# A change to a kernel

A Trainium2 kernel in Tile. Each change is traced through the code before it is run; then its result is given, and at the end why.

## The inputs

From the reference program:

~~~python
D_MODEL = 1024
BATCH = 1
SEQ = 1024
DEPTH = 1
HEAD_DIM = 64
A_HEADS = 8
A_KV_HEADS = 2
A_GROUP = A_HEADS // A_KV_HEADS
B_HEADS = 8
A_Q_W = A_HEADS * HEAD_DIM
A_KV_W = A_KV_HEADS * HEAD_DIM
B_W = B_HEADS * HEAD_DIM
MIX_W = A_Q_W + B_W
D_IN = A_Q_W + 2 * A_KV_W + 3 * B_W
WINDOW = 128
BLK = 128
ROPE_THETA = 500000.0
ROT_DIM = HEAD_DIM // 4
GRID_W = 64
NA_KH = 8
NA_KW = 16
D_FF = 2816
CONV_W = 3
EPS = 1e-6
kernel_name = "hybrid_window_gqa_neighbourhood_convffn"
_drawn_inputs = setup_inputs
def setup_inputs(seed: int = 0) -> dict:
    key = jax.random.key(seed)
    ks = jax.random.split(key, 16)
    f32 = jnp.float32
    nrm = lambda k, shape, s: jax.random.normal(k, shape, f32) * s
    return {
        "x": jax.random.normal(ks[0], (BATCH, SEQ, D_MODEL), f32),
        "norm_mix": 1.0 + nrm(ks[1], (DEPTH, D_MODEL), 0.02),
        "w_in": nrm(ks[2], (DEPTH, D_MODEL, D_IN), D_MODEL ** -0.5),
        "sink": nrm(ks[3], (DEPTH, A_HEADS), 0.5),
        "rpb": nrm(ks[4], (DEPTH, B_HEADS, 2 * NA_KH - 1, 2 * NA_KW - 1), 0.1),
        "norm_a": 1.0 + nrm(ks[5], (DEPTH, A_Q_W), 0.02),
        "norm_b": 1.0 + nrm(ks[6], (DEPTH, B_W), 0.02),
        "w_out": nrm(ks[7], (DEPTH, MIX_W, D_MODEL), MIX_W ** -0.5),
        "norm_ffn": 1.0 + nrm(ks[8], (DEPTH, D_MODEL), 0.02),
        "w_gate": nrm(ks[9], (DEPTH, D_MODEL, D_FF), D_MODEL ** -0.5),
        "w_up": nrm(ks[10], (DEPTH, D_MODEL, D_FF), D_MODEL ** -0.5),
        "conv_w": nrm(ks[11], (DEPTH, CONV_W, D_FF), CONV_W ** -0.5),
        "conv_b": nrm(ks[12], (DEPTH, D_FF), 0.02),
        "w_down": nrm(ks[13], (DEPTH, D_FF, D_MODEL), D_FF ** -0.5),
        "norm_final": 1.0 + nrm(ks[14], (D_MODEL,), 0.02),
    }
def setup_inputs(seed=0):
    import zlib
    import numpy as np
    out = dict(_drawn_inputs(seed))
    spreads = {}
    factors = {'sink': 8.0,
     'norm_a': 5.099,
     'norm_b': 5.049,
     'norm_ffn': 5.244,
     'conv_b': 7.326,
     'norm_final': 2.87}
    for name, (base, spread) in spreads.items():
        noise = np.random.default_rng([zlib.crc32(name.encode()), seed]).standard_normal(out[name].shape)
        drawn = base * np.exp(spread * noise) if base else spread * noise
        out[name] = __import__('jax').numpy.asarray(drawn.astype(out[name].dtype))
    for name, factor in factors.items():
        out[name] = (out[name] * factor).astype(out[name].dtype)
    return out
~~~

## The kernel

This version passes the check below. Parts that the changes do not touch are left out, as marked.

~~~python
from contextlib import ExitStack
import concourse.bass as bass
import concourse.tile as tile
# ... lines 4 to 9 stand in the diff
D, S, HD = 1024, 1024, 64
KT = D // 128
NB = S // 128
HALF = 512
ROT = 16
DFF = 2816
FT = DFF // 128
GROUP = 4
# ... lines 18 to 29 stand in the diff
RPB_W = 2 * KW - 1
RPB_LEN = RPB_W * (2 * ROWS - 1)
# ... lines 32 to 37 stand in the diff
    with ExitStack() as ctx:
        pool = lambda name, bufs, **kw: ctx.enter_context(tc.tile_pool(name=name, bufs=bufs, **kw))
        cpool = pool("const", 1)
        lpool = pool("long", 1)
        psum = pool("psum", 2, space=PSUM)
        attention_pools = ctx.enter_context(ExitStack())
        inner = lambda name, bufs: attention_pools.enter_context(tc.tile_pool(name=name, bufs=bufs))
        wpool = inner("weights", 3)
# ... lines 46 to 51 stand in the diff
        def tmp(name, dt=F32, n=S):
            return tpool.tile([128, n], dt, name=name, tag="t", padded_shape=[128, S + 2])
        def bank(name, tag):
            return psum.tile([128, HALF], F32, name=name, tag=tag)
        f32 = lambda ap: ap.bitcast(F32)
        tsl = lambda h: slice(h * HALF, (h + 1) * HALF)
        col = lambda c: par[:, c:c + 1]
        par = cpool.tile([128, C_END], F32, name="par")
        nc.scalar.dma_start(par[:, 0:C_SINK], small)
        ones = cpool.tile([128, 128], F32, name="ones")
# ... lines 62 to 67 stand in the diff
        ident = cst[:, K_ID:K_ID + 128]
        def load_x(k, parts=1):
            xt = big("xt", "op")
            n = S // parts
            for i in range(parts):
                nc.sync.dma_start(xt[:, i * n:(i + 1) * n], xT[k, :, i * n:(i + 1) * n])
            return xt
        head = [[wpool.tile([128, 4, 128], dt, name="w0", tag=tag, bufs=n) for dt, tag, n in ((F32, "raw", 2), (F32R, "whi", 3), (F32R, "wlo", 3))] for _ in range(2)]
        for ks in (slice(0, 1), slice(1, 4)):
            for m, (raw, _, _) in enumerate(head):
                nc.scalar.dma_start(raw[:, ks], w_in[m, :, ks, :])
        xts = [load_x(0, 2), load_x(1, 2)]
        ctx.enter_context(tc.manual_schedule(engines={mybir.EngineType.PE}))
        warm = cpool.tile([128, 1], F32, name="warm")
        nc.scalar.activation(warm, eps, AF.Square)
        warm_ps = psum.tile([128, HALF], F32, name="warm_ps", tag="pt")
        for _ in range(WARM):
            nc.tensor.matmul(warm_ps[:, 0:128], ones, ones, start=True, stop=True)
        mark = {}
        def behind(*names):
            stack = ExitStack()
            for n in names:
                stack.enter_context(tc.issue_after(mark[n].ins))
            return stack
        def fetch_w(src):
            raw = wpool.tile([128, 4, 128], F32, name="raw", tag="raw", bufs=2)
            nc.sync.dma_start(raw, src)
            return raw
# ... lines 96 to 102 stand in the diff
        def block(ps, w, x, h, first, last):
            nc.tensor.matmul(ps, w[0], x[0][:, tsl(h)], start=first, stop=False)
            nc.tensor.matmul(ps, w[0], x[1][:, tsl(h)], start=False, stop=False)
            nc.tensor.matmul(ps, w[1], x[0][:, tsl(h)], start=False, stop=last)
        def product(ps, ws, xs, h):
            for i, (w, x) in enumerate(zip(ws, xs, strict=True)):
                block(ps, w, x, h, i == 0, i == len(ws) - 1)
                yield
        def split_scaled(src, scale, name, tag):
            hi, lo = big(name + "h", tag, F32R), big(name + "l", tag, F32R)
            nc.scalar.activation(hi, src, AF.Copy, scale=scale)
            nc.vector.scalar_tensor_tensor(lo, src, scale, f32(hi[:, :]), op0=ALU.mult, op1=ALU.subtract)
            return hi, lo
        def split(src, name, tag):
            hi, lo = big(name + "h", tag, F32R), big(name + "l", tag, F32R)
# ... lines 118 to 131 stand in the diff
            return acc
        def inverse_power(sq, dim, tag):
            ps = bank("st", tag)
            for c in range(4):
                nc.tensor.transpose(ps[:, c * 128:(c + 1) * 128], sq[:, c * 128:(c + 1) * 128], ident)
            v = cpool.tile([128, 4], F32, name="v4", tag="v4", bufs=4)
            nc.vector.tensor_reduce(v, ps[:, :].rearrange("p (c w) -> p c w", w=128), axis=mybir.AxisListType.X, op=ALU.add)
            nc.vector.tensor_scalar(v, v, 1.0 / dim, EPS, op0=ALU.mult, op1=ALU.add)
            nc.gpsimd.tensor_tensor(v, v, minus_half, op=ALU.pow)
            return v
        def inverse_narrow(sqs, dim, tag, n=4):
            ps = bank("ss", tag)
            for i, sq in enumerate(sqs):
                for c in range(n):
                    nc.tensor.matmul(ps[:, c:c + 1], sq[:, c * 128:(c + 1) * 128], ones[:, 0:1], start=c == 0 and i == 0,
                                     stop=i == len(sqs) - 1, skip_group_check=True)
            v = cpool.tile([128, 4], F32, name="v4", tag="v4", bufs=4)
            nc.scalar.activation(v[:, 0:n], ps[:, 0:n], AF.Sqrt, bias=eps, scale=float(D) / dim)
            nc.vector.reciprocal(v[:, 0:n], v[:, 0:n])
            return v
        def widen(v, tag, n=4):
            wide = bank("sw", tag)
# ... lines 154 to 164 left out
        def rotate(t, n, order=()):
# ... lines 166 to 168 left out
            rows = lambda s: t[4 * s:n:8].rearrange("a (c w) -> a c w", w=128)
# ... lines 170 to 175 left out
            mark["turned"] = nc.vector.tensor_tensor(f[m], f[m], u[m], op=ALU.add)
# ... lines 177 to 179 left out
        def split_pair(t):
            a, b = big("q", "op", F32R), big("q", "op", F32R)
            nc.scalar.activation(a, t, AF.Copy, scale=-HD ** -0.5)
            lo = t[:, :].bitcast(F32R)
# ... lines 184 to 192 left out
                mark["low"] = nc.vector.scalar_tensor_tensor(x[lo], t[hi], -HD ** -0.5, f32(x[hi, :]), op0=ALU.mult, op1=ALU.subtract)
            return [a, b]
        def split_first_k(t):
            a, b = big("ka", "op", F32R), big("kb", "op", F32R)
            up, down = slice(0, 64), slice(64, 128)
            nc.scalar.activation(a[up], t[up], AF.Copy)
            nc.vector.tensor_tensor(b[up], t[up], f32(a[up, :]), op=ALU.subtract)
            nc.vector.tensor_tensor(a[down], t[up], f32(a[up, :]), op=ALU.subtract)
            nc.scalar.activation(b[down], t[up], AF.Copy)
            return a, b
        def split_qk(t):
            a, b, q = big("ka", "op", F32R), big("kb", "op", F32R), big("q", "op", F32R)
            by = cst[:, K_SCALE:K_SCALE + 1]
            for h in range(2):
                nc.scalar.activation(a[:, tsl(h)], t[:, tsl(h)], AF.Copy, scale=by)
                nc.vector.scalar_tensor_tensor(b[:, tsl(h)], t[:, tsl(h)], by, f32(a[:, tsl(h)]), op0=ALU.mult, op1=ALU.subtract)
# ... lines 209 to 213 left out
        def split_k(t, e):
            a, b = big("ka", "op", F32R), big("kb", "op", F32R)
            o = 64 - e
            nc.scalar.activation(a[e:e + 64], t[e:e + 64], AF.Copy)
            nc.sync.dma_start(f32(b[o:o + 64, :]), f32(a[e:e + 64, :]))
# ... lines 219 to 246 stand in the diff
            if i == 0:
                ka[g] = split_k(t, 0) if g else split_first_k(t)
# ... lines 249 to 338 stand in the diff
                o4 = st["o"][:, :].rearrange("p (j w) -> p j w", w=128)
                for e in range(2):
                    me, other = slice(64 * e, 64 * e + 64), slice(64 - 64 * e, 128 - 64 * e)
                    nc.scalar.activation(ot[me], o4[other, e::2, :], AF.Copy)
                    for i in range(2):
# ... lines 344 to 350 stand in the diff
            nc.sync.dma_start(raw, src)
            x = apool.tile([128, 5, 128], F32, name="xb", tag="xb")
            a = raw[:, 0:1]
            view = lambda d0, step, n: bass.AP(
                tensor=a.tensor, offset=a.offset + RAW_LEN - 1 - 8 * (d0 + 1),
                ap=[list(a.ap[0]), [-8 * step, n], [-RPB_W, ROWS], [-1, 8]])
            mk = cst[:, K_MB:K_MB + 640].rearrange("p (v r c) -> p v r c", r=ROWS, c=8)
            xv = x[:, :, :].rearrange("p v (r c) -> p v r c", c=8)
            nc.gpsimd.tensor_tensor(xv[:, 1:4], mk[:, 1:4], view(-1, 1, 3), op=ALU.subtract)
            nc.gpsimd.tensor_tensor(xv[:, 0::4], mk[:, 0::4], view(-1, 2, 2), op=ALU.subtract)
# ... lines 361 to 367 stand in the diff
            def q_step(b):
                def go():
                    if b == 0:
                        bias_of[h] = bias_of.pop(h, None) or bias_tiles(h)
                    if b == 4 and h < 7:
# ... lines 373 to 408 stand in the diff
                if mix[i] is None:
                    mix[i] = big("mixb", "mix")
                ot = apool.tile([128, HALF], F32, name="ot", tag="ot", bufs=1)
                w = lambda ap: ap.rearrange("p (b r c) -> p b r c", r=ROWS, c=8)
                o = st["o"][half]
                nc.scalar.activation(ot[me], o[other], AF.Copy)
# ... lines 415 to 422 stand in the diff
                self.m, self.grid = m, m >= 6
            def load(self):
                raw, self.raw = (fetch_w(w_in[self.m, :, k:k + 4, :]) for k in (0, 4))
                self.w = halve_w(raw)
            def load_rest(self):
                self.w += halve_w(self.raw)
            def run(self):
                self.t = tmp("t")
                if self.m < 17:
                    for h in range(2):
                        ps = bank("pj", "pj")
                        yield from product(ps, self.w, xg, h)
                        with tc.high_priority(offset=500), behind(*["low"] * (self.m == 3 and h == 1)):
                            evacuate(self.t, ps, h, self.grid)
                else:
                    ps = [bank("pj", "pj") for _ in range(2)]
                    for k in range(KT):
                        for h in range(2):
                            block(ps[h], self.w[k], xg[k], h, k == 0, k == KT - 1)
                            yield
                        if k % 2:
                            mg[k // 2] = split(mix[k // 2], "mg", "xg")
# ... lines 445 to 455 stand in the diff
            def load(self):
                self.w = load_w(w_out[self.d, :, 0:4, :])
            def load_rest(self):
                pass
            def run(self):
                d = self.d
                h1[d] = big("h1", "mix" if d < 4 else "op")
                xt = tmp("xr")
                nc.sync.dma_start(xt, xT[d])
                for h in range(2):
                    ps = bank("pj", "pj")
                    yield from product(ps, self.w, mg[0:4], h)
                    with tc.high_priority(offset=500):
                        nc.vector.tensor_tensor(h1[d][:, tsl(h)], ps, xt[:, tsl(h)], op=ALU.add)
            def post(self):
                pass
        xg, first = [None] * KT, [Project(0), Project(1)]
        def split_x(k, h):
            g = col(C_NMIX + k)
            hi, lo = (t[:, tsl(h)] for t in xg[k])
# ... lines 476 to 489 left out
        for p, (_, hi, lo) in zip(first, head):
# ... lines 491 to 499 left out
        nsink = cpool.tile([128, 8], F32, name="nsink")
# ... lines 501 to 518 left out
        raw, hi, lo = big("raw3", "mix"), big("whi3", "mix", F32R), big("wlo3", "mix", F32R)
# ... lines 520 to 525 left out
        for _ in product(ps3[0], third.w, xg, 0):
# ... lines 527 to 530 left out
        for _ in range(3):
            next(rest3)
        for h in range(2):
            nc.scalar.activation(rstd1[:, tsl(h)], widen(vs1[h], "pt"), AF.Copy)
        for p, ps in zip(first, banks):
# ... lines 536 to 538 left out
            if p is first[0]:
                jobs[1].load()
                jobs[1].load_rest()
        for _ in rest3:
            pass
        for p in first:
            with tc.high_priority(offset=400), behind(*["turned"] * p.m):
                turn(p.m, p.t)
        for h in range(2):
            evacuate(third.t, ps3[h], h, False)
        with tc.high_priority(offset=400):
            with behind("turned"):
                turn(third.m, third.t)
# ... lines 552 to 571 stand in the diff
                    break
# ... lines 573 to 580 stand in the diff
                if i + 2 < len(jobs):
                    with behind(*["stack"] * (i == 1)):
                        jobs[i + 2].load()
                for n, _ in enumerate(job.run()):
                    yield True
                    if i == 0:
# ... lines 587 to 590 left out
                        continue
# ... lines 592 to 596 left out
                if i == 0:
                    with behind("stack", "copied"):
                        jobs[2].load_rest()
                    with behind("weights", "weights low"):
                        make_stacks(third)
                if isinstance(job, Project):
                    waiting.append(job)
                while len(waiting) > 2:
                    settle(0)
# ... lines 606 to 612 stand in the diff
            if h == 0:
                live["op"] += 1
                norm["a"] = big("rstda", "op")
            nc.scalar.activation(norm["a"][:, tsl(h)], widen(norm["v", h], "pt"), AF.Copy)
# ... lines 617 to 630 stand in the diff
        units = []
        for g in range(2):
            for b in range(NB):
                q, t = unit_window(g, b)
                units.append((q, t, [3 * g, 3 * g + 1, 3 * g + 2] if b == 0 else [], 0, 1))
# ... lines 636 to 641 stand in the diff
        for u, (q, t, need, kind, ahead) in enumerate(units):
            flat.append((q, t, need, kind))
        debt = 0.0
        def start(u):
            return [(flat[u][2], s) for s in flat[u][0]]
        order = []
        queue_q = [(u, s) for u in range(len(flat)) for s in flat[u][0]]
        qpos = 0
        def q_until(u, limit):
            nonlocal qpos
            res = []
            while qpos < len(queue_q) and queue_q[qpos][0] <= u and len(res) < limit:
                res.append(queue_q[qpos])
                qpos += 1
            return res
        def run_q(items):
            for u, s in items:
                while any(m not in done for m in flat[u][2]):
                    assert next(filler)
                s()
        sums = {}
# ... lines 663 to 673 stand in the diff
            run_q([item])
        fill(FILL1 - 8)
        for u in range(len(flat)):
            q, t, need, kind = flat[u]
# ... lines 678 to 712 stand in the diff
            nc.sync.dma_start(raw, w_out[d, :, 4:8, :])
            t = big("wo", "op", F32R)[:, :].rearrange("p (s j c) -> p s j c", s=2, c=128)
            nc.scalar.activation(t[:, 0], raw, AF.Copy)
            nc.vector.tensor_tensor(t[:, 1], raw, f32(t[:, 0]), op=ALU.subtract)
            return [(t[:, 0, j, :], t[:, 1, j, :]) for j in range(4)]
        fill(5)
        with tc.high_priority(offset=500):
            vb2 = [inverse_power(last[:, tsl(h)], 512, "pt") for h in range(2)]
        fill(4)
        mg[4:8] = [(big("mgh", "xg", F32R), big("mgl", "xg", F32R)) for _ in range(4)]
        for h in range(2):
            wide = widen(vb2[h], "pt")
# ... lines 725 to 731 stand in the diff
                wo = [load_wo(d, wpool) for d in range(2)]
                fill(3)
        while next(filler, None) is not None:
            pass
# ... lines 736 to 738 left out
        spilled = [dram.tile([128, S], F32, name="h1d", tag=f"h1d{d}") for d in range(KT)]
        half = lambda name: fpool.tile([128, HALF], F32, name=name, tag="tt", bufs=6)
        def split_w(src, n):
            pad = [128, 4, 128]
            hi = fpool.tile([128, n, 128], F32R, name="whi", tag="wh", bufs=9, padded_shape=pad)
            lo = fpool.tile([128, n, 128], F32R, name="wlo", tag="wl", bufs=9, padded_shape=pad)
            nc.scalar.activation(hi, src, AF.Copy)
            nc.vector.tensor_tensor(lo, src, f32(hi[:, :, :]), op=ALU.subtract)
            return [(hi[:, j, :], lo[:, j, :]) for j in range(n)]
        def load_raw(src, n):
            raw = fpool.tile([128, n, 128], F32, name="raw", tag="raw", bufs=3, padded_shape=[128, KT, 128])
            nc.sync.dma_start(raw, src)
# ... lines 751 to 764 left out
        at = lambda k, h: h1[k][:, tsl(h)]
        def settle_out():
# ... lines 767 to 769 left out
            s2 = half("s2")
# ... lines 771 to 777 left out
        def pure(f):
            raw = load_raw(w_gate[f], KT)
# ... lines 780 to 802 left out
        for h in range(2):
            for d in range(KT):
# ... lines 805 to 817 left out
                if h == 1 and d == 2:
                    wide = widen(v, "pt")
# ... lines 820 to 824 left out
        class Weights:
            def __init__(self, f):
                self.f = f
                self.steps = [self.load, self.w11, self.w12, self.s1, self.s2, self.s4, self.s3, self.a22]
# ... lines 829 to 840 left out
            def s2(self):
# ... lines 842 to 856 left out
        class Gated:
            def __init__(self, f, y="o", z="s"):
                self.f, self.tags, self.gs = f, (y, z), None
# ... lines 860 to 905 left out
        X, first_of = {}, {}
# ... lines 907 to 911 left out
        def sums(unit):
# ... lines 913 to 928 left out
        wide = widen(v, "pt")
# ... lines 930 to 972 left out
        NP = KT // 2
        PARTS = [(0, 4), (4, 4), (8, 3)]
        PRODUCTS = [("11", "11"), ("12", "21"), ("s1", "t1"), ("s2", "t2"), ("s4", "22"), ("s3", "t3"), ("22", "t4")]
# ... lines 976 to 983 left out
        def down_raw(p, j, c):
            f, n = PARTS[c]
            if p == len(PRODUCTS) - 1:
# ... lines 987 to 989 left out
                raw = last_raw[-1][:, i % 2:i % 2 + 1, 0:n]
            else:
                raw = fpool.tile([128, 2, n, 128], F32, name="raw", tag="raw", bufs=3, padded_shape=[128, 2, 4, 128])
            of = {"11": (0, 0), "12": (0, 1), "21": (1, 0), "22": (1, 1)}
            parts = {"s1": ("21", "22"), "s2": ("11",), "s4": ("12",), "s3": ("11", "21")}.get(PRODUCTS[p][0], (PRODUCTS[p][0],))
# ... lines 995 to 998 left out
        def down_weights(p, j, c):
            name, (f, n) = PRODUCTS[p][0], PARTS[c]
            raw = raws.pop((p, j, c))
            src = raw[:, 0]
            if name[0] == "s":
                if name == "s1":
                    at_tile, k0 = (j, 4 * c) if c < 2 else (NP + j // 2, 4 * (j % 2))
                    if at_tile not in sum_tiles:
                        sum_tiles[at_tile] = big("sum", "op")[:, :].rearrange("p (k c) -> p k c", c=128)
                    kept[j, c] = sum_tiles[at_tile][:, k0:k0 + n]
                src = kept.get((j, c), src)
                if name == "s3":
                    src = fpool.tile([128, 4, 128], F32, name="ws", tag="tt", bufs=6)[:, 0:n]
# ... lines 1012 to 1020 left out
        def x_split(p, k):
            t = xraw.pop((p, k))
            hi, lo = t[:, 0:HALF], t[:, HALF:S]
# ... lines 1024 to 1034 left out
        pend, owed = None, [units[1], units[3]]
        for i, f in enumerate(FO[HEAD:]):
# ... lines 1037 to 1079 left out
            pend = u
# ... lines 1081 to 1091 left out
        sq, todo, vs = {}, [], {}
        whole, quarters = slice(0, HALF), (slice(0, HALF // 2), slice(HALF // 2, HALF))
        at_res = lambda d, h, cols: res[d][:, h * HALF + cols.start:h * HALF + cols.stop]
        def add(d, h, ps, cols=whole):
            x = at_res(d, h, cols)
            nc.vector.tensor_tensor(x, ps[:, cols], x, op=ALU.add)
        def square(d, h):
            s2 = half("s2")
# ... lines 1100 to 1107 left out
        def finish(h, v, cols=whole, split=False):
            n = (cols.stop - cols.start) // 128
            wide, again = widen(v, "pt", n), widen(v, "pt", n)
# ... lines 1111 to 1119 left out
        def leave(p, j, ps):
            lo, hi = j, j + NP
            if p == 0:
                mark["kept"] = nc.scalar.activation(c_at(j), ps, AF.Copy)
            else:
                d, h = {1: (lo, 0), 2: (hi, 1), 3: (lo, 1), 4: (lo, 1), 5: (hi, 1), 6: (hi, 0)}[p]
                add(d, h, ps)
                if p in (1, 4, 5, 6):
                    square(d, h)
        def leave_quarter(j, ps, cols):
            x = at_res(j + NP, 0, cols)
            add(j + NP, 0, ps, cols)
            s2 = parts[cols.start, j] = half("s2")[:, cols]
# ... lines 1133 to 1174 left out
        parts = {}
        for k, cols in enumerate(quarters):
# ... lines 1177 to 1196 left out
def _column_order():
    import numpy as np
    a, order = np.arange(64), np.array(_ROT_ORDER)
    tiles = []
# ... lines 1201 to 1203 left out
    for hp in range(4):
# ... lines 1205 to 1208 left out
def _constants():
# ... lines 1210 to 1219 left out
    rows = (rk >= r0) & (rk < r0 + KH)
# ... lines 1221 to 1230 left out
def _layout(inputs):
    import numpy as np
    g = {n: np.asarray(a) for n, a in inputs.items()}
    cols = lambda v: v.reshape(-1, 128).T
# ... lines 1235 to 1255 left out
def kernel(**inputs):
# ... lines 1257 to 1261 left out
    for name, a in _layout(inputs).items():
        arrays[f"in_{name}_dram"] = a
        args.append(nc.dram_tensor(f"in_{name}_dram", a.shape, mybir.dt.from_np(a.dtype), kind="ExternalInput").ap())
    args.append(nc.dram_tensor("out_0_dram", (KT, 128, S), F32, kind="ExternalOutput").ap())
# ... lines 1266 to 1270 left out
~~~

## The check

Each version is built for the chip and then run in the instruction-level simulator with its race detector on. The run must end, and the outputs must be finite and agree with the reference within bounds. A version can fail by a data race, a semaphore race, a deadlock, NaN or inf, wrong values, a read of memory that it has not written, or a refusal by the build. The simulator fills memory that was never written with NaN and refuses most reads of bytes that still belong to an earlier tile. Tile gives a tile its slot at its first write; tiles of one tag take their slots in the order in which the code first writes them, while other ready work may be reordered; a deadlock over slots is found when the kernel is built.

## Change 1, to the kernel above

~~~diff
--- before.py
+++ after.py
@@ -4,6 +4,8 @@
 from concourse import mybir
 F32 = mybir.dt.float32
 F32R = mybir.dt.float32r
+F16 = mybir.dt.float16
+I32 = mybir.dt.int32
 AF = mybir.ActivationFunctionType
 ALU = mybir.AluOpType
 PSUM = bass.MemoryType.PSUM
@@ -18,12 +20,12 @@
 EPS = 1e-6
 MASKED = 1e30
 LAG, LATE = 3, 13
-VGAP = 3
 FILL0, FILL1 = 22, 12
-RATES = [43, 50, 21, 21, 21, 21, 13, 19, 20, 17]
-SPARE = (3, 6)
-AHEAD = 2
-EVA = (1, 3, 5, 8)
+RATES = [43, 54, 23, 23, 22, 22, 18, 16, 13, 12]
+AHEAD = 4
+TURNED, PS, HLS, SPARE_A, SHARE, LOWS = 4, 4, 2, (2, 5), 4, 1
+LEAD = 3
+SPARE_B = [(1, 3), (1, 3), (3,), ()]
 WARM = 8
 REST = 11
 ROWS, GW, KH, KW = 16, 64, 8, 16
@@ -32,6 +34,7 @@
 RAW_LEN = RPB_W * (ROWS - 1) + 24
 C_NMIX, C_NFFN, C_NFIN, C_NA, C_NB, C_CW, C_CB, C_SINK = 0, 8, 16, 24, 28, 32, 98, 120
 C_END = 128
+V_TOP, P_TOP, TINY = 2.0 ** 14, 2.0 ** 15, 1e-30
 K_ID, K_MA, K_MB, K_SCALE, K_END = 0, 128, 512, 1152, 1153
 def hybrid_layer(tc, xT, w_in, w_out, w_gate, w_up, w_down, small, sink, rpb, consts, rope, out):
     nc = tc.nc
@@ -46,6 +49,7 @@
         tpool = inner("temps", 3)
         apool = inner("att", 2)
         spool = inner("stats", 6)
+        vpool = inner("values", 4)
         slots = {"xg": 16, "op": 14, "mix": 8, "rstd": 1}
         def big(name, tag, dt=F32):
             return lpool.tile([128, S], dt, name=name, tag=tag, bufs=slots[tag])
@@ -62,6 +66,8 @@
         nc.gpsimd.memset(ones, 1.0 / D)
         eps = cpool.tile([128, 1], F32, name="eps")
         nc.gpsimd.memset(eps, EPS)
+        p_top = cpool.tile([128, 1], F32, name="p_top")
+        nc.gpsimd.memset(p_top, P_TOP)
         minus_half = cpool.tile([128, 4], F32, name="minus_half")
         nc.gpsimd.memset(minus_half, -0.5)
         cst = cpool.tile([128, K_END], F32, name="cst")
@@ -96,7 +102,7 @@
         def halve_w(raw):
             hi, lo = (wpool.tile([128, 4, 128], F32R, name=n, tag=n) for n in ("whi", "wlo"))
             mark["weights"] = nc.scalar.activation(hi, raw, AF.Copy)
-            mark["weights low"] = nc.vector.tensor_tensor(lo, raw, f32(hi[:, :, :]), op=ALU.subtract)
+            mark["weights low"] = (nc.gpsimd if LOWS and mark.get("attention") else nc.vector).tensor_tensor(lo, raw, f32(hi[:, :, :]), op=ALU.subtract)
             return [(hi[:, j, :], lo[:, j, :]) for j in range(4)]
         def load_w(src):
             return halve_w(fetch_w(src))
@@ -118,14 +124,14 @@
             nc.scalar.activation(hi, src, AF.Copy)
             nc.vector.tensor_tensor(lo, src, f32(hi[:, :]), op=ALU.subtract)
             return hi, lo
-        def squares(tiles, halves=1):
+        def squares(tiles, halves=1, scales=None):
             acc = None
             n = S // halves
-            for t in tiles:
+            for k, t in enumerate(tiles):
                 s2 = tmp("sq")
                 for i in range(halves):
                     cols = slice(i * n, (i + 1) * n)
-                    nc.scalar.activation(s2[:, cols], t[:, cols], AF.Square)
+                    nc.scalar.activation(s2[:, cols], t[:, cols], AF.Square, scale=scales[k] if scales else 1.0)
                     if acc is not None:
                         nc.vector.tensor_tensor(s2[:, cols], s2[:, cols], acc[:, cols], op=ALU.add)
                 acc = s2
@@ -219,28 +225,43 @@
             nc.vector.tensor_tensor(b[e:e + 64], t[e:e + 64], f32(a[e:e + 64, :]), op=ALU.subtract)
             nc.sync.dma_start(f32(a[o:o + 64, :]), f32(b[e:e + 64, :]))
             return a, b
-        def split_v(t, halves):
-            v = [big("v", "op", F32R) for _ in halves]
-            return [x[:, :].rearrange("p (c w) -> p c w", w=128) for x in v], [lambda g=g: value_half(t, halves, v, g) for g in range(2)]
-        def value_half(t, halves, v, g):
-            if True:
-                ps = bank("vt", "pt")
-                for c in range(4):
-                    nc.tensor.transpose(ps[:, c * 128:(c + 1) * 128], t[:, (4 * g + c) * 128:(4 * g + c + 1) * 128], ident)
-                for i, e in enumerate(halves):
-                    src = ps[:, :].rearrange("p (c w) -> p c w", w=128)[:, :, e * 64:e * 64 + 64]
-                    dst = v[i][:, :].rearrange("p (c w) -> p c w", w=128)[:, 4 * g:4 * g + 4]
-                    with tc.high_priority(offset=60):
-                        mark["value"] = nc.scalar.activation(dst[:, :, 0:64], src, AF.Copy)
-                        nc.vector.tensor_tensor(dst[:, :, 64:128], src, f32(dst[:, :, 0:64]), op=ALU.subtract)
+        both = []
+        gains, ups = cpool.tile([128, 8], F32, name="gains"), [None] * 8
+        def scaled_gain(i, up, c):
+            ups[i] = up
+            nc.gpsimd.tensor_tensor(gains[:, i:i + 1], col(c), up, op=ALU.mult)
+        def split_v(t, rows):
+            n = rows.stop - rows.start
+            top, down = (vpool.tile([128, 1], F32, name=x, tag=x) for x in ("top", "down"))
+            up = cpool.tile([128, 1], F32, name="up", tag="up", bufs=6)
+            nc.vector.tensor_reduce(top[rows], t[rows, :], axis=mybir.AxisListType.X, op=ALU.max, apply_absolute_value=True)
+            nc.vector.tensor_scalar(top[rows], top[rows], TINY, None, op0=ALU.max)
+            nc.vector.tensor_scalar(top[rows].bitcast(I32), top[rows].bitcast(I32), 0x7F800000, None, op0=ALU.bitwise_and)
+            nc.vector.reciprocal(down[rows], top[rows])
+            nc.vector.tensor_scalar(down[rows], down[rows], V_TOP, None, op0=ALU.mult)
+            nc.vector.tensor_scalar(up[rows], top[rows], 1.0 / (V_TOP * P_TOP), None, op0=ALU.mult)
+            if n == 64:
+                nc.gpsimd.tensor_copy(up[0:64], up[rows])
+            flat = tpool.tile([128, 2 * S], F16, name="vhl", tag="t", padded_shape=[128, 2 * S + 4])
+            hl = flat[:, :].rearrange("p (c s w) -> p c s w", s=2, w=128)
+            if n == 128 or not both:
+                both.append(big("v", "op").bitcast(F16)[:, :].rearrange("p (e c s w) -> p e c s w", c=NB, s=2, w=64))
+            v = both[-1] if n == 128 else both[0][:, len(va):len(va) + 1]
+            src = t[rows, :].rearrange("p (c w) -> p c w", w=128)
+            mark["value"] = nc.scalar.activation(hl[rows, :, 0], src, AF.Copy, scale=down[rows])
+            nc.vector.scalar_tensor_tensor(hl[rows, :, 1], src, down[rows], hl[rows, :, 0], op0=ALU.mult, op1=ALU.subtract)
+            for i, k in enumerate(range(rows.start, rows.stop, 64)):
+                nc.sync.dma_start(v[:, i].rearrange("p c s w -> p (c s) w"), flat[k:k + 64], transpose=True)
+            return [v[:, i].rearrange("p c s w -> p c (s w)") for i in range(n // 64)], up
         qa, ka, va, qb, kb, vb = {}, {}, {}, {}, {}, {}
         mix = [None] * 8
         def turn(m, t):
             g, i = divmod(m, 3)
             if i == 0:
-                (va[g],), parts = split_v(t, (1,))
-                for part in parts:
-                    part()
+                (v,), up = split_v(t, slice(64, 128))
+                va[g] = v
+                for i in range(2):
+                    scaled_gain(2 * g + i, up, C_NA + 2 * g + i)
             rotate(t, 64 if i == 0 else 128, ["back"] * (m in (1, 2)))
         def stacks(m, t):
             g, i = divmod(m, 3)
@@ -249,90 +270,93 @@
             else:
                 qa[g, i - 1] = split_pair(t) if g else split_first(t)
         def post(m, t):
-            rest = None
             if m < 6:
                 turn(m, t)
                 stacks(m, t)
             else:
                 hp, i = divmod(m - 6, 3)
                 if i == 0:
-                    (vb[2 * hp], vb[2 * hp + 1]), (begin, rest) = split_v(t, (0, 1))
-                    begin()
+                    v, up = split_v(t, slice(0, 128))
+                    for e in range(2):
+                        vb[2 * hp + e] = v[e]
+                    scaled_gain(4 + hp, up, C_NB + hp)
                 else:
                     h = 2 * hp + i - 1
                     qb[h], kb[h] = split_qk(t)
-            return rest
         def near(b):
             return [c for c in (b - 1, b, b + 1) if 0 <= c < NB]
         def scores(q, k, b):
             cs = near(b)
             n = 128 * len(cs)
-            ps = bank("s", "s")
+            turns_of["s"] += 1
+            ps = bank("s", ("s", "pt")[turns_of["s"] % 2])
             qs = q[:, b * 128:(b + 1) * 128]
             for i in range(2):
                 nc.tensor.matmul(ps[:, 0:n], qs, k[i][:, cs[0] * 128:cs[0] * 128 + n], start=i == 0, stop=i == 1)
             return ps, n
-        pairs = [0]
-        def pair_tile(spare=False):
-            pairs[0] += 1
-            if spare and pairs[0] % 7 in SPARE:
-                return lpool.tile([128, 2, 386], F32, name="p", tag="mix", bufs=slots["mix"], padded_shape=[128, 2, 512])
-            return apool.tile([128, 2, 386], F32, name="p", tag="p", bufs=5)
-        def softmax(st, j, ps, n, bias, nsink=None):
-            w = lambda ap: ap.rearrange("p (c w) -> p c w", w=128)
-            p = st["p"]
-            with tc.high_priority(offset=50):
-                nm = spool.tile([128, 1], F32, name="nm")
-                if j == 0:
-                    st["sm"], st["n"] = spool.tile([128, 2], F32, name="sm"), [n, n]
-                sm, st["n"][j] = st["sm"], n
-                if nsink is not None and j == 0:
-                    nc.gpsimd.tensor_copy(p[:, 0:2, n:n + 1], nsink.rearrange("p (j o) -> p j o", o=1))
-                nc.vector.tensor_tensor_reduce(
-                    out=w(p[:, j, 0:n]), in0=w(ps[:, 0:n]), in1=bias, scale=1.0, scalar=3e38 if nsink is None else nsink[:, j:j + 1],
-                    op0=ALU.add, op1=ALU.min, accum_out=nm)
-                e = n if nsink is None else n + 1
-                nc.scalar.activation(p[:, j, 0:e], p[:, j, 0:e], AF.Exp, bias=nm, scale=-1.0, accum_out=sm[:, j:j + 1])
-                if j == 1:
+        turns_of = {"s": 0, "p": 0, "r": 0}
+        apart = lambda ap: ap.rearrange("p (c w) -> p c w", w=128)
+        stage = []
+        def staged():
+            if not stage:
+                t = big("stage", "op").bitcast(F16)
+                stage.extend(apool.tile([128, 3, 2, 128], F16, name="hl", tag=f"hl{i}", bufs=1) for i in range(HLS))
+                stage.extend(t[:, 768 * i:768 * i + 768].rearrange("p (c s w) -> p c s w", s=2, w=128) for i in range(2))
+            stage.append(stage.pop(0))
+            return stage[-1]
+        class Rows:
+            def __init__(self, spare=False):
+                pool, at = (lpool, dict(tag="mix", bufs=slots["mix"], padded_shape=[128, 2 * S])) if spare else (apool, dict(tag="turned", bufs=TURNED))
+                self.tile = pool.tile([128, 1536], F16, name="turned", **at)[:, :].rearrange("p (b i s q) -> p b i s q", i=3, s=2, q=128)
+            def softmax(self, j, ps, n, bias, nsink=None, skip=0):
+                c = n // 128
+                with tc.high_priority(offset=50):
+                    p = apool.tile([128, 386], F32, name="p", tag="p", bufs=PS)
+                    nm, sm = (spool.tile([128, 1], F32, name=x) for x in ("nm", "sm"))
+                    if nsink is not None:
+                        nc.gpsimd.tensor_copy(p[:, n:n + 1], nsink)
+                    nc.vector.tensor_tensor_reduce(
+                        out=apart(p[:, 0:n]), in0=apart(ps[:, 0:n]), in1=bias, scale=1.0, scalar=3e38 if nsink is None else nsink,
+                        op0=ALU.add, op1=ALU.min, accum_out=nm)
+                    e = n if nsink is None else n + 1
+                    nc.scalar.activation(p[:, 0:e], p[:, 0:e], AF.Exp, bias=nm, scale=-1.0, accum_out=sm)
                     nc.vector.reciprocal(sm, sm)
-                    for i, m in enumerate(st["n"]):
-                        nc.gpsimd.tensor_scalar(p[:, i, 0:m], p[:, i, 0:m], sm[:, i:i + 1], 1.0, op0=ALU.mult, op1=ALU.mult)
-        def split_pt(ps, n):
-            ph = apool.tile([128, HALF], F32R, name="ph", tag="ph")
-            pl = apool.tile([128, HALF], F32R, name="pl", tag="pl")
-            with tc.high_priority(offset=60):
-                nc.scalar.activation(ph[:, 0:n], ps[:, 0:n], AF.Copy)
-                nc.vector.tensor_tensor(pl[:, 0:n], ps[:, 0:n], f32(ph[:, 0:n]), op=ALU.subtract)
-            return ph, pl
+                    hl, x = staged(), apart(p[:, 0:n])
+                    hi, lo = (hl[:, 0:c, s] for s in range(2))
+                    turns_of["r"] += 1
+                    if (turns_of["r"] * SHARE) % 8 < SHARE:
+                        nc.gpsimd.tensor_scalar(x, x, sm, P_TOP, op0=ALU.mult, op1=ALU.mult)
+                        nc.scalar.activation(hi, x, AF.Copy)
+                        nc.gpsimd.tensor_tensor(lo, x, hi, op=ALU.subtract)
+                    else:
+                        nc.vector.tensor_scalar(sm, sm, P_TOP, None, op0=ALU.mult)
+                        nc.scalar.activation(hi, x, AF.Copy, scale=sm)
+                        nc.vector.scalar_tensor_tensor(lo, x, sm, hi, op0=ALU.mult, op1=ALU.subtract)
+                    nc.sync.dma_start(self.tile[:, j, skip:skip + c].rearrange("p i s q -> p (i s) q"), hl[:, 0:c], transpose=True)
         def unit_window(g, b):
             cs, n = near(b), 128 * len(near(b))
-            ps4 = [None] * 4
             mask = cst[:, K_MA:K_MA + 384].rearrange("p (c w) -> p c w", w=128)
             mask = mask[:, cs[0] - b + 1:cs[-1] - b + 2]
             st = {}
             def q_step(j):
                 def go():
                     if j % 2 == 0:
-                        st["p"] = pair_tile(True)
+                        turns_of["p"] += 1
+                        st[j // 2] = Rows(turns_of["p"] % 6 in SPARE_A)
                     ps, _ = scores(qa[g, j // 2][j % 2], ka[g], b)
-                    softmax(st, j % 2, ps, n, mask, nsink[:, 4 * g + j - j % 2:4 * g + j - j % 2 + 2])
-                    ps4[j] = st["p"][:, j % 2, :]
+                    st[j // 2].softmax(j % 2, ps, n, mask, nsink[:, 4 * g + j:4 * g + j + 1], cs[0] - b + 1)
                 return go
-            def t_step(i):
+            def v_step(i):
                 def go():
                     if i == 0:
                         st["o"] = bank("o", "o")
-                    pt = bank("pt", "pt")
-                    for j in range(4):
-                        nc.tensor.transpose(pt[:, j * 128:(j + 1) * 128], ps4[j][:, i * 128:(i + 1) * 128], ident)
-                    ph, pl = split_pt(pt, HALF)
-                    def v_step():
-                        o, v = st["o"], va[g]
-                        nc.tensor.matmul(o, v[:, cs[i], :], ph, start=i == 0, stop=False)
-                        nc.tensor.matmul(o, v[:, cs[i], :], pl, start=False, stop=i == len(cs) - 1)
-                        if i == len(cs) - 1:
-                            leave()
-                    return v_step
+                    v = va[g]
+                    for k in range(2):
+                        for s in range(2):
+                            nc.tensor.matmul(st["o"][:, 256 * k:256 * k + 256], v[:, cs[i]], st[k].tile[:, :, cs[i] - b + 1, s], start=i == 0 and s + k == 0,
+                                             stop=s == 1 and i == len(cs) - 1, skip_group_check=True)
+                    if i == len(cs) - 1:
+                        leave()
                 return go
             def leave():
                 ot = apool.tile([128, 2, 128], F32, name="ot", tag="ot", bufs=1, padded_shape=[128, 4, 128])
@@ -344,7 +368,7 @@
                         if mix[2 * g + i] is None:
                             mix[2 * g + i] = big("mixa", "mix")
                         nc.vector.tensor_tensor(mix[2 * g + i][me, b * 128:(b + 1) * 128], o4[me, e + 2 * i, :], ot[me, i, :], op=ALU.add)
-            return [q_step(j) for j in range(4)], [t_step(i) for i in range(len(cs))]
+            return [q_step(j) for j in range(4)], [v_step(i) for i in range(len(cs))]
         def bias_tiles(h):
             raw = apool.tile([128, RAW_LEN], F32, name="rr", tag="rr", bufs=1)
             src = bass.AP(tensor=rpb.tensor, offset=rpb.offset + h * RPB_LEN, ap=[[RPB_W, ROWS], [1, 8], [1, RAW_LEN]])
@@ -361,7 +385,6 @@
             return x
         bias_of = {}
         def units_grid(h):
-            ps4 = [None] * NB
             st = {"begun": [False, False]}
             e = 64 * (h % 2)
             me, other = slice(e, e + 64), slice(64 - e, 128 - e)
@@ -373,36 +396,32 @@
                         bias_of[h + 1] = bias_tiles(h + 1)
                     x = bias_of[h]
                     if b % 2 == 0:
-                        st["p"] = pair_tile()
+                        st[b // 2] = Rows(b // 2 in SPARE_B[h // 2])
                     sel = slice(2, 5, 2) if b == 0 else slice(0, 3, 2) if b == NB - 1 else slice(1, 4)
                     ps, n = scores(qb[h], kb[h], b)
-                    softmax(st, b % 2, ps, n, x[:, sel, :])
-                    ps4[b] = st["p"][:, b % 2, :]
+                    st[b // 2].softmax(b % 2, ps, n, x[:, sel, :], None, int(b == 0))
                 return go
-            def t_step(c):
+            def v_step(c):
                 def go():
                     if c == 0:
                         st["o"] = [bank("o", "o") for _ in range(2)]
-                    bs = near(c)
-                    pt = bank("pt", "pt")
-                    for i, b in enumerate(bs):
-                        at = near(b).index(c) * 128
-                        nc.tensor.transpose(pt[:, i * 128:(i + 1) * 128], ps4[b][:, at:at + 128], ident)
-                    ph, pl = split_pt(pt, 128 * len(bs))
-                    def v_step():
-                        for half in range(2):
-                            inb = [b for b in bs if b // 4 == half]
-                            if not inb:
-                                continue
-                            lo, hi = (inb[0] - bs[0]) * 128, (inb[-1] - bs[0] + 1) * 128
-                            dst = st["o"][half][:, (inb[0] % 4) * 128:(inb[-1] % 4 + 1) * 128]
-                            final = c == (4 if half == 0 else NB - 1)
-                            nc.tensor.matmul(dst, vb[h][:, c, :], ph[:, lo:hi], start=not st["begun"][half], stop=False, skip_group_check=True)
-                            nc.tensor.matmul(dst, vb[h][:, c, :], pl[:, lo:hi], start=False, stop=final, skip_group_check=True)
-                            st["begun"][half] = True
-                            if final:
-                                leave(half)
-                    return v_step
+                    for half in range(2):
+                        inb = [b for b in near(c) if b // 4 == half]
+                        if not inb:
+                            continue
+                        final = c == (4 if half == 0 else NB - 1)
+                        pairs = sorted({b // 2 for b in inb})
+                        for k in pairs:
+                            mine = [b for b in inb if b // 2 == k]
+                            dst = st["o"][half][:, (mine[0] % 4) * 128:(mine[-1] % 4 + 1) * 128]
+                            runs = st[k].tile[:, :, :, :, :].rearrange("p b i s q -> p (b i) s q")
+                            k0 = 3 * (mine[0] % 2) + c - mine[0] + 1
+                            for s in range(2):
+                                nc.tensor.matmul(dst, vb[h][:, c], runs[:, k0:k0 + 2 * len(mine) - 1:2, s], start=not st["begun"][half],
+                                                 stop=final and s == 1, skip_group_check=True)
+                                st["begun"][half] = True
+                        if final:
+                            leave(half)
                 return go
             def leave(half):
                 i = 4 + h // 2
@@ -415,8 +434,8 @@
                 dst = mix[i][me, :].rearrange("p (r b c) -> p b r c", b=NB, c=8)[:, 4 * half:4 * half + 4]
                 nc.vector.tensor_tensor(dst, w(o[me, :]), w(ot[me, :]), op=ALU.add)
             chunks = [[0], [1, 2], [3, 4], [5, 6, 7]]
-            return [([q_step(2 * i), q_step(2 * i + 1)], [t_step(c) for c in chunks[i]]) for i in range(4)]
-        done, later = set(), []
+            return [([q_step(2 * i), q_step(2 * i + 1)], [v_step(c) for c in chunks[i]]) for i in range(4)]
+        done = set()
         mg, h1, norm = [None] * 8, [None] * KT, {}
         class Project:
             def __init__(self, m):
@@ -445,11 +464,8 @@
                     for h in range(2):
                         evacuate(self.t, ps[h], h, self.grid)
             def post(self):
-                rest = post(self.m, self.t)
-                if rest is None:
-                    done.add(self.m)
-                else:
-                    later.append([VGAP, rest, self.m])
+                post(self.m, self.t)
+                done.add(self.m)
         class OutA:
             def __init__(self, d):
                 self.d = d
@@ -552,20 +568,13 @@
             with behind("value"):
                 nc.scalar.activation(warm, eps, AF.Exp)
         live = {"op": 0}
-        needs = lambda m: 2 if m < 6 and m % 3 else 2 if m >= 6 and m % 3 == 0 else 3
+        needs = lambda m: 2 if m < 6 else 3 if m % 3 else 1
         waiting = []
         def make_stacks(job):
             with tc.high_priority(offset=400):
                 stacks(job.m, job.t)
             done.add(job.m)
         def settle(age):
-            if later:
-                later[0][0] -= 1
-                if later[0][0] > 0:
-                    return
-                _, last_half, m = later.pop(0)
-                last_half()
-                done.add(m)
             while waiting and (len(waiting) > 1 or age >= (LATE if waiting[0].m == 3 else LAG)):
                 m = waiting[0].m
                 if live["op"] + needs(m) > slots["op"]:
@@ -573,8 +582,6 @@
                 live["op"] += needs(m)
                 with behind(*["stack", "low"] * (m == 3)):
                     waiting.pop(0).post()
-                if later:
-                    return
         aux = {}
         def rest():
             for i, job in enumerate(jobs[1:]):
@@ -606,7 +613,7 @@
                     if len(waiting) > 2:
                         yield False
         def square_a():
-            norm["sq"] = squares(mix[0:4], 2)
+            norm["sq"] = squares(mix[0:4], 2, ups[0:4])
         def narrow_a(h):
             norm["v", h] = inverse_power(norm["sq"][:, tsl(h)], 512, "pt")
         def wide_a(h):
@@ -617,14 +624,14 @@
         def normed_a(i, h):
             x = lambda: mix[i][:, tsl(h)]
             return lambda: nc.vector.scalar_tensor_tensor(
-                x(), x(), col(C_NA + i), norm["a"][:, tsl(h)], op0=ALU.mult, op1=ALU.mult)
+                x(), x(), gains[:, i:i + 1], norm["a"][:, tsl(h)], op0=ALU.mult, op1=ALU.mult)
         aux[11, 8] = square_a
         for h in range(2):
             aux[12, 6 + 2 * h], aux[12, 12 + 3 * h] = (lambda h=h: narrow_a(h)), (lambda h=h: wide_a(h))
         for i in range(4):
             aux[13, 3 * i + 2], aux[13, 3 * i + 4] = normed_a(i, 0), normed_a(i, 1)
         filler = rest()
-        live["op"] = sum(needs(m) for m in range(3))
+        live["op"] = 2 + sum(needs(m) for m in range(3))
         def fill(n):
             while n > 0 and next(filler, False):
                 n -= 1
@@ -636,6 +643,7 @@
         for h in range(8):
             for i, (q, t) in enumerate(units_grid(h)):
                 units.append((q, t, [6 + 3 * (h // 2), 7 + h + h // 2] if i == 0 else [], 1, 2))
+        mark["attention"] = True
         fill(FILL0)
         rates = RATES
         flat = []
@@ -663,11 +671,10 @@
         def square_b(u):
             if u == 40:
                 sums["b"] = big("sqb", "op")
-                nc.scalar.activation(sums["b"], mix[4], AF.Square)
+                nc.scalar.activation(sums["b"], mix[4], AF.Square, scale=ups[4])
             s2 = tmp("sq")
-            nc.scalar.activation(s2, mix[5 if u == 40 else 6], AF.Square)
+            nc.scalar.activation(s2, mix[5 if u == 40 else 6], AF.Square, scale=ups[5 if u == 40 else 6])
             nc.vector.tensor_tensor(sums["b"], sums["b"], s2, op=ALU.add)
-        pend = None
         for i, item in enumerate(q_until(1, 4 + AHEAD)):
             if i > 1:
                 fill(2)
@@ -678,35 +685,28 @@
             if kind == 0 and u < 14:
                 mine = q_until(u + 2, 4)
             else:
-                mine = q_until(min(u + 2, len(flat) - 1), 99)
-            events = []
-            for ts in t:
-                events += [("t", ts), ("v", None)]
+                mine = q_until(min(u + LEAD, len(flat) - 1), 99)
+            events = [("v", s) for s in t]
             for i, item in enumerate(mine):
-                events.insert(min(EVA[i] if kind == 0 else 2 * i + 1, len(events)), ("q", item))
+                events.insert(min(2 * i + 1, len(events)), ("q", item))
             wi = u // 8 if u < 16 else 2 + (u - 16) // 4
             per = RATES[wi] / (8 if u < 16 else 4) / len(events)
             if u in (40, 44):
                 square_b(u)
             for what, e in events:
-                if what == "t":
-                    nxt = e()
-                elif what == "v":
-                    if pend is not None:
-                        pend()
-                    pend = nxt
+                if what == "v":
+                    e()
                 else:
                     run_q([e])
                 debt += per
                 fill(int(debt))
                 debt -= int(debt)
-            live["op"] -= 7 if u in (7, 15) else 4 if u >= 16 and u % 4 == 3 else 0
+            live["op"] -= 6 + u // 15 if u in (7, 15) else 3 + u // 4 % 2 if u >= 16 and u % 4 == 3 else 0
         fill(2)
-        pend()
         last = tmp("sq")
         with tc.high_priority(offset=500):
             for h in range(2):
-                nc.scalar.activation(last[:, tsl(h)], mix[7][:, tsl(h)], AF.Square)
+                nc.scalar.activation(last[:, tsl(h)], mix[7][:, tsl(h)], AF.Square, scale=ups[7])
                 nc.vector.tensor_tensor(last[:, tsl(h)], last[:, tsl(h)], sums["b"][:, tsl(h)], op=ALU.add)
         def load_wo(d, pools):
             raw = pools.tile([128, 4, 128], F32, name="raw", tag="raw", bufs=2 if pools is wpool else 3, padded_shape=[128, 4 if pools is wpool else 8, 128])
@@ -725,7 +725,7 @@
             for i in range(4):
                 x = mix[4 + i][:, tsl(h)]
                 hi, lo = (t[:, tsl(h)] for t in mg[4 + i])
-                nc.vector.scalar_tensor_tensor(x, x, col(C_NB + i), wide, op0=ALU.mult, op1=ALU.mult)
+                nc.vector.scalar_tensor_tensor(x, x, gains[:, 4 + i:5 + i], wide, op0=ALU.mult, op1=ALU.mult)
                 nc.scalar.activation(hi, x, AF.Copy)
                 nc.vector.tensor_tensor(lo, x, f32(hi), op=ALU.subtract)
             if h == 0:
~~~

### Trace

1. Diff in order.
- Constants: F16 and I32 added; VGAP, SPARE and EVA dropped; LEAD=3, TURNED=4, PS=4, HLS=2, SPARE_A, SPARE_B and new RATES added; V_TOP=2^14, P_TOP=2^15.
- New pool `values`; new tiles `p_top`, `gains`, `up`.
- `halve_w`: the low part goes to `nc.gpsimd` once `mark["attention"]` is set.
- `squares`: per-tile `scales`.
- `split_v`: per-channel power-of-two scaling, F16 hi/lo, DMA transposes into a packed "op" tile.
- `turn`, `post`: gains, `done`.
- `scores`: PSUM tags "s" and "pt" alternate.
- `Rows`, `staged`: probabilities go to F16 hi/lo and are transposed by DMA; tags "turned", "mix", "hl0", "hl1", and a "stage" tile in "op".
- Window and grid v steps: new matmul indexing.
- `live` counts, norm scales, main loop without `pend`.

2. Value scaling. `top` is a row's absolute maximum, floored at 1e-30, then masked with 0x7F800000, leaving 2^e. The bitcast is 4 bytes to 4 bytes, and the Trainium skill says bit-vector immediates are raw patterns; the mask is 255·2^23, exact in fp32 as well. `down` = 2^14/2^e, so scaled values stay below 2^15, under the F16 limit. `up` = 2^e/2^29. Probabilities reach at most 2^15. The product of scales is undone by `up` exactly. No overflow.

3. Does `up` cover all 128 partitions for the window heads? `split_v(t, slice(64, 128))` writes `up[64:128]`, then `nc.gpsimd.tensor_copy(up[0:64], up[rows])` fills the rest. A window mix tile holds two query heads sharing one KV head, so both halves need the same 64 factors. For the grid, rows 0..128 hold heads 2hp and 2hp+1, matching the halves of `mix[4 + hp]`. Six calls, `bufs=6`: every `ups[i]` stays live.

4. `turn`: `for i in range(2): scaled_gain(...)` rebinds `i`. Afterwards `rotate(t, 64 if i == 0 else 128, ...)` sees i=1, so m=0 and m=3 now rotate 128 rows, not 64. Does this spoil V? The reads of `t[rows, :]` by the reduce, the activation and the `scalar_tensor_tensor` precede `rotate` in code, and Tile orders a later write behind them. After that, `split_first_k` and `split_k(t, 0)` read only t[0:64]. The rotated K rows are rows `t[4 * s:64:8]`, a prefix of `t[4 * s:128:8]`, the form already used for query tiles. The table indexing is in left-out lines. As far as printed lines show, the extra rotation hits dead rows.

5. Value layout. `flat` is 2048 F16 columns ordered (c, s, w=128), padded to 2S+4 halves = 4104 B, equal to S+2 floats. The transpose takes `flat[k:k + 64]`, [64, 2048], to [128, 16, 64]: block (c s) lands at v[key, c, s, channel]. Then `p c (s w)` gives 128 stationary columns: hi channels on output partitions 0..63, lo on 64..127. The `leave` functions add `o[other]` to `o[me]`, so hi plus lo. The window's shared tile: m=0 finds `both` empty and takes index `len(va)`=0; m=3 takes index 1. Grid calls append their own. Element size is 2 bytes and 64 and 128 partitions are multiples of 16, as the Trainium skill requires. Offsets are multiples of 256 B. All new transposes are on `nc.sync`, one stream, so the cross-stream corruption does not arise.

6. Rows indices, window. A tile is 2·3·2·128 = 1536 halves. b=0: cs=[0,1], skip=1, writes 1..2; v steps read `cs[i] - b + 1` = 1, 2. b=4: writes and reads 0..2. b=7: skip=0, reads 0, 1. No unwritten column is read. Output columns 256k..256k+255 carry j=2k, 2k+1, the order `o4` expects. Start is set only at i=0, k=0, s=0; k=1 finds clear bits and overwrites. Correct under the bank-wide clear.

7. Rows indices, grid. c=0: inb [0,1], k0=1, slice 1:4:2 gives 1 and 3; b=0 at 1, b=1 at 3+0. Right. c=3: pair 1 gives [2,3], k0=2, entries 2 and 4: b=2 i=2, b=3 i=1. Half 1 has [4], k0=0, with start set. c=7: [6,7], k0=2, entries 2 and 4: b=6 i=2, b=7 i=1. `begun` allows one start per bank, and finals fall at c=4 and c=7 as before. Merging (b i) is contiguous: strides 768 and 256.

8. Softmax operands. `p` has 386 columns and uses at most 385. On even turns GpSimd scales in place and subtracts, all in SBUF; on odd turns `sm` is multiplied by P_TOP and ScalarE and VectorE use it. GpSimd never touches PSUM. `hl` is reused after four calls; a WAR against its DMA is a Tile dependency. `p_top` is written and not read, which does no harm.

9. Slots of "turned". Window: units u, u+1, u+2 hold six rows; any six consecutive turns contain two with turn%6 in (2,5), so four sit in "turned". It fits exactly. Grid with `SPARE_B[3]` empty: at unit 41 the first q for unit 44 wants a fifth slot, since block 40 is read until chunk 2. Deadlock? Events are v1, q, v2, q. PE needs only a score bank for that q, not the row slot; v2 reads blocks 40 and 41, written earlier, and frees the slot. At unit 43, order v5, q, v6: v6 frees block 42. The waiting DMA proceeds.

10. "mix" slots. Pair 1: mix 0..5 plus two spares is 8. Pair 2: mix 0..6 plus one is 8; unit 35's spare is asked for at unit 32, after those of 29 and 31 are dead. Pair 3 asks for no spare, so mix 7 fits.

11. "op" slots. Initially 2 + 6 = 8 (shared v, stage, three pairs); m=3..5 reach 14. u=7 returns 6; m=6 and m=7 give 12; u=15 returns 7, including the shared v. Grid heads return 3 then 4, matching 3+3+1. At u=14 the q for unit 17 needs m=6 and m=7, which fit, so `assert next(filler)` is not starved by this count. At pair 3: 7, stage, `sqb` and four `h1` make 13.

12. PSUM. Tags s, pt, o, pj at two banks fill 8. Alternating scores onto "pt" adds users, whose reader is VectorE and needs no later PE work. SBUF in `att` shrinks: 15440+8192 B gives way to about 21.5 KB, so space is not an issue.

13. Scales at the norms. `Square` with `scale=ups[k]` restores true magnitudes before the mean; `gains` = gain·up multiplies the raw mix. `ups[4]` to `ups[7]` are paired with mix 4..7. `mark["value"]` is still set before `behind("value")`. `later` and `pend` have no printed user left.

14. Weighing. No printed line yields a failure. The riskiest place is the shadowed `i` rotating V rows, closed by `split_v` reading them earlier and `split_k(t, 0)` reading only rows 0..63; next is the fifth "turned" row, closed by the v step that follows on PE. Residual doubt lies in builder acceptance of the transpose shapes and `bitcast` on a tile. Forecast: it passes.

Verdict before the run: it passes the check (chance of passing: 82 in 100).

### Result

The version passed the check. It also gave the right result on a Trainium2 chip.

## Why change 1 passed

A near version was refused by the build:

~~~text
ValueError: I-596: Engine Pool is invalid for TensorScalarPtr instruction. Must be DVE. A scalar_tensor_tensor runs only on the Vector engine (DVE), and the compiler refuses the program. Use nc.vector.scalar_tensor_tensor
  line 672, in hybrid_layer: run_q([item])
  line 660, in run_q: s()
  line 339, in go: st[j // 2].softmax(j % 2, ps, n, mask, nsink[:, 4 * g + j:4 * g + j + 1], cs[0] - b + 1)
  line 326, in softmax: nc.gpsimd.scalar_tensor_tensor(lo, apart(p[:, 0:n]), sm, hi, op0=ALU.mult, op1=ALU.subtract)
~~~

From that version to this one (the hunks that bear on the fault; 4 others are left out):

~~~diff
--- before.py
+++ after.py
@@ -22,7 +22,9 @@
 LAG, LATE = 3, 13
 FILL0, FILL1 = 22, 12
-RATES = [43, 50, 21, 21, 21, 21, 13, 19, 20, 17]
+RATES = [43, 54, 23, 23, 22, 22, 18, 16, 13, 12]
 AHEAD = 4
-TURNED, PS, HLS, SPARE_A = 4, 3, 3, (2, 5)
+TURNED, PS, HLS, SPARE_A, SHARE, LOWS = 4, 4, 2, (2, 5), 4, 1
+LEAD = 3
+SPARE_B = [(1, 3), (1, 3), (3,), ()]
 WARM = 8
 REST = 11
@@ -293,5 +295,5 @@
                 nc.tensor.matmul(ps[:, 0:n], qs, k[i][:, cs[0] * 128:cs[0] * 128 + n], start=i == 0, stop=i == 1)
             return ps, n
-        turns_of = {"s": 0, "p": 0}
+        turns_of = {"s": 0, "p": 0, "r": 0}
         apart = lambda ap: ap.rearrange("p (c w) -> p c w", w=128)
         stage = []
@@ -320,9 +322,15 @@
                     nc.scalar.activation(p[:, 0:e], p[:, 0:e], AF.Exp, bias=nm, scale=-1.0, accum_out=sm)
                     nc.vector.reciprocal(sm, sm)
-                    nc.vector.tensor_scalar(sm, sm, P_TOP, None, op0=ALU.mult)
-                    hl = staged()
+                    hl, x = staged(), apart(p[:, 0:n])
                     hi, lo = (hl[:, 0:c, s] for s in range(2))
-                    nc.scalar.activation(hi, apart(p[:, 0:n]), AF.Copy, scale=sm)
-                    nc.gpsimd.scalar_tensor_tensor(lo, apart(p[:, 0:n]), sm, hi, op0=ALU.mult, op1=ALU.subtract)
+                    turns_of["r"] += 1
+                    if (turns_of["r"] * SHARE) % 8 < SHARE:
+                        nc.gpsimd.tensor_scalar(x, x, sm, P_TOP, op0=ALU.mult, op1=ALU.mult)
+                        nc.scalar.activation(hi, x, AF.Copy)
+                        nc.gpsimd.tensor_tensor(lo, x, hi, op=ALU.subtract)
+                    else:
+                        nc.vector.tensor_scalar(sm, sm, P_TOP, None, op0=ALU.mult)
+                        nc.scalar.activation(hi, x, AF.Copy, scale=sm)
+                        nc.vector.scalar_tensor_tensor(lo, x, sm, hi, op0=ALU.mult, op1=ALU.subtract)
                     nc.sync.dma_start(self.tile[:, j, skip:skip + c].rearrange("p i s q -> p (i s) q"), hl[:, 0:c], transpose=True)
         def unit_window(g, b):
~~~

The easiest place to break is the low half of the probabilities in `softmax`, where work moves to GpSimd. The near version wrote `nc.gpsimd.scalar_tensor_tensor(lo, apart(p[:, 0:n]), sm, hi, ...)`, and the build refused it: "A scalar_tensor_tensor runs only on the Vector engine (DVE)". That rule comes from the message.

This version uses two branches, chosen by `(turns_of["r"] * SHARE) % 8 < SHARE`. With `SHARE` 4, even counts take GpSimd and odd counts take Vector.

On the GpSimd branch the fused operation becomes `nc.gpsimd.tensor_scalar(x, x, sm, P_TOP, ...)`, a ScalarE copy to `hi`, then `nc.gpsimd.tensor_tensor(lo, x, hi, op=ALU.subtract)`. Every operand is an SBUF tile, so the skill page's ban on GpSimd in PSUM is kept. The other branch keeps the fused form as `nc.vector.scalar_tensor_tensor`.

The message also says Pool is invalid for "TensorScalarPtr". Yet a GpSimd `tensor_scalar` with a pointer scalar builds here, and stood in the kernel before the change (`nc.gpsimd.tensor_scalar(p[:, i, 0:m], ...)`). The refusal thus concerns the `scalar_tensor_tensor` form.

Both branches give p·sm·2^15, so the row tile has one scale, which `up` removes.

The trace in hindsight. The forecast was right. Step 8 came nearest: it follows both branches and places GpSimd's operands in SBUF. It never asks whether each GpSimd instruction is one that the engine may run, which is the rule the near version broke. Steps 6, 7 and 9 close the index and slot risks.

Two details of the trace are wrong, and neither changes the forecast. In step 11 the need list of m=6 and m=7 belongs to unit 16 (`if i == 0 else []`); unit 17's list is empty, though the q steps of both units are drawn at u=14. In step 13 the name `pend` does still stand in printed lines (`pend, owed = None, [units[1], units[3]]`), but that line binds it afresh. Recounted: `up` is 2^e/2^29, `hl` returns after 2 + 2 = 4 calls, the new `att` tiles total 12288 + 6176 + 3072 = 21536 B, and pair 3 in "op" totals 7 + 1 + 1 + 4 = 13.

Step 4 leans on left-out lines of `rotate`. The result settles step 14's doubt about transpose shapes and `bitcast` on a tile.

To carry over. When elementwise work moves to GpSimd, check each instruction form as well as its memory: the build takes `tensor_scalar` and `tensor_tensor` there with the ops used here but refuses `scalar_tensor_tensor`, which must stay on Vector or be split.
